# A change to a kernel

A Trainium2 kernel in raw Bass. Each change is traced through the code before it is run; then its result is given, and at the end why.

## The inputs

From the reference program:

~~~python
D_MODEL = 1024
BATCH = 1
SEQ = 512
DEPTH = 2
N_MEM = 256
EPS = 1e-6
MLA_HEADS = 8
MLA_Q_RANK = 384
MLA_KV_RANK = 256
MLA_NOPE = 64
MLA_ROPE = 32
MLA_V = 64
ROPE_BASE = 10000.0
Q_BLOCK = 128
HG_HEADS = 4
HG_KEY = 128
HG_VAL = 128
HG_CHUNK = 64
HG_KW = HG_HEADS * HG_KEY
HG_VW = HG_HEADS * HG_VAL
GM_GROUPS = 4
GM_GROUP_CH = 128
GM_CHUNK = 128
GM_WIDTH = GM_GROUPS * GM_GROUP_CH
X_HEADS = 4
X_HEAD_DIM = D_MODEL // X_HEADS
D_FF = -(-8 * D_MODEL // (3 * 256)) * 256
IN_SIZES = (MLA_Q_RANK, MLA_KV_RANK, MLA_ROPE,
            HG_KW, HG_KW, HG_VW, HG_VW,
            2 * GM_WIDTH,
            3 * D_MODEL)
IN_WIDTH = sum(IN_SIZES)
kernel_name = "hybrid_mla_hgrn2_gmlp_block"
_drawn_inputs = setup_inputs
def setup_inputs(seed: int = 0) -> dict:
    key = jax.random.key(seed)
    ks = iter(jax.random.split(key, 40))
    f32 = jnp.float32
    def w(shape, fan_in):
        return jax.random.normal(next(ks), shape, f32) * fan_in ** -0.5
    def gain(shape):
        return 1.0 + 0.05 * jax.random.normal(next(ks), shape, f32)
    L = DEPTH
    x = jax.random.normal(next(ks), (BATCH, SEQ, D_MODEL), f32)
    mem = jax.random.normal(next(ks), (BATCH, N_MEM, D_MODEL), f32)
    offset = jax.random.randint(next(ks), (BATCH, 1), 0, 1024, dtype=jnp.int32)
    positions = offset + jnp.arange(SEQ, dtype=jnp.int32)[None, :]
    return {
        "x": x, "mem": mem, "positions": positions,
        "mix_norm": gain((L, D_MODEL)),
        "w_in": w((L, D_MODEL, IN_WIDTH), D_MODEL),
        "mla_q_norm": gain((L, MLA_Q_RANK)),
        "mla_w_uq": w((L, MLA_Q_RANK, MLA_HEADS * (MLA_NOPE + MLA_ROPE)), MLA_Q_RANK),
        "mla_kv_norm": gain((L, MLA_KV_RANK)),
        "mla_w_ukv": w((L, MLA_KV_RANK, MLA_HEADS * (MLA_NOPE + MLA_V)), MLA_KV_RANK),
        "hg_lower_bounds": 0.5 * jax.random.normal(next(ks), (L, HG_KW), f32),
        "hg_head_norm": gain((L, HG_VAL)),
        "gm_ln_g": gain((L, GM_WIDTH)),
        "gm_ln_b": 0.02 * jax.random.normal(next(ks), (L, GM_WIDTH), f32),
        "gm_w_s": w((L, GM_GROUPS, GM_CHUNK, GM_CHUNK), GM_CHUNK),
        "gm_b_s": 1.0 + 0.02 * jax.random.normal(next(ks), (L, GM_GROUPS, GM_CHUNK), f32),
        "w_branch_a": w((L, MLA_HEADS * MLA_V, D_MODEL), MLA_HEADS * MLA_V),
        "w_branch_b": w((L, HG_VW, D_MODEL), HG_VW),
        "w_branch_c": w((L, GM_WIDTH, D_MODEL), GM_WIDTH),
        "w_mix_out": w((L, D_MODEL, D_MODEL), D_MODEL),
        "xa_norm": gain((L, D_MODEL)),
        "mem_norm": gain((L, D_MODEL)),
        "xa_w_q": w((L, D_MODEL, D_MODEL), D_MODEL),
        "xa_w_kv": w((L, D_MODEL, 2 * D_MODEL), D_MODEL),
        "xa_w_o": w((L, D_MODEL, D_MODEL), D_MODEL),
        "ffn_norm": gain((L, D_MODEL)),
        "ffn_w_in": w((L, D_MODEL, 2 * D_FF), D_MODEL),
        "ffn_w_out": w((L, D_FF, D_MODEL), D_FF),
        "final_norm": gain((D_MODEL,)),
    }
def setup_inputs(seed=0):
    import zlib
    import numpy as np
    out = dict(_drawn_inputs(seed))
    spreads = {}
    factors = {'mla_q_norm': 8.0,
     'mla_kv_norm': 6.441,
     'hg_lower_bounds': 12.187,
     'gm_ln_g': 3.35,
     'gm_ln_b': 8.0,
     'gm_b_s': 6.175,
     'xa_norm': 8.0,
     'mem_norm': 5.479}
    for name, (base, spread) in spreads.items():
        noise = np.random.default_rng([zlib.crc32(name.encode()), seed]).standard_normal(out[name].shape)
        drawn = base * np.exp(spread * noise) if base else spread * noise
        out[name] = __import__('jax').numpy.asarray(drawn.astype(out[name].dtype))
    for name, factor in factors.items():
        out[name] = (out[name] * factor).astype(out[name].dtype)
    return out
~~~

## The kernel

This version passes the check below. Parts that the changes do not touch are left out, as marked.

~~~python
from contextlib import ExitStack
import numpy as np
import concourse.bass as bass
from concourse import mybir
F32 = mybir.dt.float32
F32R = mybir.dt.float32r
BF16 = mybir.dt.bfloat16
I32 = mybir.dt.int32
ALU = mybir.AluOpType
ACT = mybir.ActivationFunctionType
AX = mybir.AxisListType
P = 128
DM, T, L, NM = 1024, 512, 2, 256
EPS = 1e-6
KT = DM // P
TT = T // P
QR, KVR, NOPE, ROPE, VD, HA = 384, 256, 64, 32, 64, 8
HG, CH = 4, 32
NCH = T // CH
XH, XD = 4, 256
FF = 2816
FT = FF // P
O_CQ, O_CKV = 0, QR
O_KR = O_CKV + KVR
O_HQ = O_KR + ROPE
O_HF, O_HI, O_HG = O_HQ + 512, O_HQ + 1024, O_HQ + 1536
O_GU = O_HQ + 2048
O_GV = O_GU + 512
O_GATE = O_GV + 512
NEG = -1e30
VECS = [("mix_norm", 8, L), ("final_norm", 8, 1), ("xa_norm", 8, L), ("mem_norm", 8, L), ("ffn_norm", 8, L), ("mla_q_norm", 3, L),
        ("mla_kv_norm", 2, L), ("hg_head_norm", 1, L), ("gm_ln_g", 4, L), ("gm_ln_b", 4, L),
        ("hg_lower_bounds", 4, L)]
VROW, VCUR, VN = {}, {}, {}
# ... lines 35 to 39 left out
VROWS, VCOLS = _r, _c
LEVELS = [16, 8, 4, 2, 1]
NL = len(LEVELS)
CUM, SUF = NL, NL + 1
C_ID, C_TRI, C_IDB, C_NEGB, C_SEG = 0, P, 2 * P, 5 * P // 2, 3 * P
C_MASK = C_SEG
C_FREQ = C_MASK + (NL + 1) * CH
CCOLS = C_FREQ + 2
TABLES = 4
# ... lines 49 to 54 left out
    for c0, v in ((C_IDB, np.eye(P)), (C_NEGB, np.where(i[None, :] > i[:, None], NEG, 0.0))):
# ... lines 56 to 61 left out
    freq = (10000.0 ** (-np.arange(0, ROPE, 2) / ROPE)).astype(np.float32)
# ... lines 63 to 65 left out
PART_OF = [(3,), (0, 1), (2,)]
PARTS = 3 * HA // 4
def part(s):
    return s // 3, PART_OF[s % 3]
def key_blocks(blocks):
    return [(kb, [i for i in blocks if i >= kb]) for kb in range(max(blocks) + 1)]
# ... lines 72 to 104 left out
PLAN = plan()
READERS_PLAN = list(PLAN)
# ... lines 107 to 109 left out
UNITS = [s[1:] for s in PLAN if s[0] == "u"]
UNIT_AT = {s: n for n, s in enumerate(UNITS)}
NU = len(UNITS)
FO_KT = [8, 8, 6]
GATES = [u for u in UNITS if u[0][:5] == "gate_"]
GATE_AT = {u: i for i, u in enumerate(GATES)}
Y_OF = [("y_" + u[0][-1], u[1]) for u in GATES]
NS, NR = 4, 3
LEFT_OUT = UNIT_AT[("y_b", 3)]
PLACE = [n + (n >= LEFT_OUT) for n in range(NU)]
assert (NU + 1) % NS == 0 and (NU + 1) % NR == 0
def user(place):
    return place - (place >= LEFT_OUT)
def freed(n):
    places = [PLACE[n] + NS] + ([PLACE[n] + 1 + NS] if PLACE[n] + 1 == LEFT_OUT else [])
    return [user(q) for q in places if q != LEFT_OUT and user(q) < NU]
TOKEN_MAJOR = ("gv", "hi")
PRODUCTS = {"qn": 2, "qr": 2, "kn": 4, "v": TT}
TRANSFERS = {"qn": QR // P, "qr": QR // P, "kn": KVR // P, "v": KVR // P}
def last_of(name, j):
    return ("u", name, j * PRODUCTS[name] + PRODUCTS[name] - 1) if name in PRODUCTS else ("u", name, j)
def shape_of(name, j):
    if name == "cq" or name == "ckv":
        return KT, P
    if name in ("y_a", "y_b", "y_c"):
        return 4, P
    if name in TOKEN_MAJOR:
        return 2, HG * P
    if name in ("qn", "qr"):
        return QR // P, 2 * P
    if name in ("kn", "v"):
        return KVR // P, HA * VD
    if name == "xv":
        return 2, 512
    if name == "fo":
        return FO_KT[j % 3], P
    return KT, P
def build(nc, a, out, known):
# ... lines 148 to 151 left out
    with ExitStack() as ctx:
        sems = {}
        def sem(name):
            if name not in sems:
                sems[name] = ctx.enter_context(nc.semaphore(name))
            return sems[name]
        for e in ("tensor", "vector", "scalar", "gpsimd"):
            sem(e + "_done")
        def did(engine, *step):
            count[engine] = count.get(engine, 0) + 1
            counted["mark"][step] = (engine, phase[0], count[engine])
            return sem(engine + "_done"), 1
        def after(l, *step):
            engine, of, n = mark.get(step, ("tensor", "before", 1))
            s = sem(engine + "_done")
            if of == "before":
                return s, n
            b, t = base.get(engine, 1), total.get(engine, 1)
            if of == "after":
                return s, b + L * t + n
            if phase[0] == "after":
                return s, b + (L - 1) * t + n
            return s, l * t + (b + n)
        def own(l, engine):
            n = count.get(engine, 0)
            s = sem(engine + "_done")
            if phase[0] == "before":
                return s, n
            b, t = base.get(engine, 1), total.get(engine, 1)
            return (s, l * t + (b + n)) if phase[0] == "layer" else (s, b + L * t + n)
        def before(l, *step):
            engine, _, n = mark.get(step, ("tensor", "before", 1))
            b, t = base.get(engine, 1), total.get(engine, 1)
            return sem(engine + "_done"), l * t + max(b + n - t, 1)
        def earlier(l, engine):
            b, t = base.get(engine, 1), total.get(engine, 1)
            return sem(engine + "_done"), l * t + b
        def starts(engine):
            phase[0] = "before"
            count[engine] = 0
        def layers(engine):
            counted["base"][engine] = count[engine]
            phase[0] = "layer"
            count[engine] = 0
        def each_layer(engine):
            for l in range(L):
                count[engine] = 0
                yield l
        def ends(engine):
            counted["total"][engine] = count[engine]
            phase[0] = "after"
            count[engine] = 0
        TILE = 2048
        start = (nc.sbuf_base + 31) // 32 * 32
        def at(name, tile, shape, dt=F32):
            return nc.alloc_sbuf_tensor_at(name, shape, dt, offset=start + int(tile * TILE))
        xT = at("xT", 0, [P, KT, T])
        hH = at("hH", 8, [P, KT, T], F32R)
        hL = at("hL", 16, [P, KT, T], F32R)
        raw = at("raw", 24, [P, NR, 1024])
        wH = at("wH", 30, [P, NS, 1024], F32R)
        wL = at("wL", 38, [P, NS, 1024], F32R)
# ... lines 214 to 216 left out
        ident = at("ident", 51.75, [P, P])
        ones = at("ones", 52, [P, P])
        onesR = at("onesR", 52.25, [P, P], F32R)
        tri = at("tri", 52.5, [P, P])
        identB = at("identB", 52.75, [P, P], BF16)
        negB = at("negB", 52.875, [P, P], BF16)
        vecs = at("vecs", 53, [P, P])
        cur = at("cur", 53.25, [P, 80])
# ... lines 225 to 229 left out
        rkt, mst, rft, freq = columns[:, 0:4], columns[:, 4:8], columns[:, 8:12], columns[:, 12:14]
# ... lines 231 to 235 left out
        RA, RB, RC = B0 + 8, B0 + 16, B0 + 24
# ... lines 237 to 245 left out
        W = RC + 8
# ... lines 247 to 315 left out
        rows = at("rows", W, [P, P])
        lbw = at("lbw", W + 0.25, [P, 8, L * 4])
        xin = at("xin", RA, [P, TT, DM])
        otok = at("otok", W, [P, TT, DM])
        PS = ctx.enter_context(nc.psum_tensor("PS", [P, 8, 512], F32))
        def bank(*step):
            return PS[:, bank_of.get(step, 0), :]
        def heads_of(t, s):
            quad, blocks = part(s)
            return t[:, 2 * quad:2 * quad + 2, blocks[0] * P:(blocks[-1] + 1) * P]
        def col(name, j=0):
            return cur[:, VCUR[name] + j:VCUR[name] + j + 1]
        block = ctx.enter_context(nc.Block())
        def low_done(l, n):
            return sem("weights_low"), l * NU + (n + 1 + NR)
        def source(l, name, j):
            def cols(w, lo, n, k0=0, kt=None):
                rows_ = w.shape[1] if kt is None else kt * P
                return w[bass.ds(l, 1), k0:k0 + rows_, lo:lo + n].rearrange("o (k p) n -> p (o k) n", p=P)
            win = a["w_in"]
            at_in = {"gu": O_GU, "hq": O_HQ, "hf": O_HF, "hg": O_HG, "cq": O_CQ, "ckv": O_CKV,
                     "gate_a": O_GATE, "gate_b": O_GATE + DM, "gate_c": O_GATE + 2 * DM}
            if name in TOKEN_MAJOR:
                return cols(win, O_GV if name == "gv" else O_HI, HG * P, j * 2 * P, 2)
            if name in at_in:
                return cols(win, at_in[name] + j * P, P)
            if name == "kr":
                return cols(win, O_KR, ROPE)
            if name in ("y_a", "y_b", "y_c"):
                return cols(a["w_branch_" + name[-1]], j * P, P)
            if name == "mix":
                return cols(a["w_mix_out"], j * P, P)
            if name == "xk":
                return cols(a["xa_w_kv"], j * P, P)
            if name == "xv":
                return cols(a["xa_w_kv"], DM + (j // 4) * 512, 512, (j % 4) * 2 * P, 2)
            if name == "xq":
                return cols(a["xa_w_q"], j * P, P)
            if name == "xo":
                return cols(a["xa_w_o"], j * P, P)
            if name == "fg":
                return cols(a["ffn_w_in"], j * P, P)
            if name == "fu":
                return cols(a["ffn_w_in"], FF + j * P, P)
            return cols(a["ffn_w_out"], (j // 3) * P, P, sum(FO_KT[:j % 3]) * P, FO_KT[j % 3])
        def quarter(n):
            c = slice(n * DM // 4, (n + 1) * DM // 4)
            return xin[:, :, c], a["x"][0].rearrange("(i p) d -> p i d", p=P)[:, :, c]
        def stored(i, c0, c1):
            return out[0, i * P:(i + 1) * P, c0:c1], otok[:, i, c0:c1]
        def transfers(n):
            return TRANSFERS.get(UNITS[n][0], 1)
        def weights_of(n, t, slots, b=0):
            kt, m = shape_of(*UNITS[n])
            t = t[:, PLACE[n] % slots, :]
            if UNITS[n][0] in ("qn", "kn"):
                t = t[:, 0:kt * m]
                return t.rearrange("p (f e b c) -> p b f e c" if slots == NR else "p (f b e c) -> p b f e c", e=2, b=2, c=NOPE)[:, b]
            if UNITS[n][0] != "kr":
                return t[:, 0:kt * m]
            if slots == NR:
                return t[:, 0:KT * ROPE].rearrange("p (k o c) -> p k o c", o=1, c=ROPE).broadcast_to([P, KT, 4, ROPE])
            return t[:, 0:kt * m].rearrange("p (k g c) -> p k g c", g=4, c=ROPE)
        @block.sync
        def _(sp):
            starts("sync")
            sp.dma_start(*quarter(0)).then_inc(sem("x_in0"), 16)
            sp.dma_start(rows[0:VROWS, :], a["vectors"]).then_inc(sem("vectors_in"), 16)
            sp.dma_start(*quarter(1)).then_inc(sem("x_in1"), 16)
            sp.sem_inc(sem("weights_low"), NR)
            layers("sync")
            for l in each_layer("sync"):
                for n, (name, j) in enumerate(UNITS):
                    kt, m = shape_of(name, j)
                    sp.wait_ge(*low_done(l, user(PLACE[n] - NR)))
                    if (name, j) == ("cq", 0) or name in ("qn", "qr", "kn", "v"):
                        sp.sem_inc(sem("cq_slot_free"), 1)
                    into = sem(f"raw_in{PLACE[n] % NR}")
                    if name == "kr":
                        m = ROPE
                    dst = raw[:, PLACE[n] % NR, 0:kt * m].rearrange("p (k n) -> p k n", k=kt)
                    if name in ("v", "kn"):
                        c0 = NOPE if name == "v" else 0
                        src = a["mla_w_ukv"][bass.ds(l, 1)].rearrange("o (k p) (h c) -> p (o k) h c", p=P, c=NOPE + VD)
                        dst = dst.rearrange("p k (h c) -> p k h c", c=VD)
                        for k in range(kt):
                            sp.dma_start(dst[:, k], src[:, k, :, c0:c0 + VD]).then_inc(into, 16)
                    elif name == "qn":
                        src = a["mla_w_uq"][bass.ds(l, 1)].rearrange("o (k p) (h c) -> p (o k) h c", p=P, c=NOPE + ROPE)
                        dst = dst.rearrange("p k (h c) -> p k h c", c=NOPE)
                        for k in range(kt):
                            sp.dma_start(dst[:, k], src[:, k, 4 * j:4 * j + 4, 0:NOPE]).then_inc(into, 16)
                    elif name == "qr":
                        src = a["mla_w_uq"][bass.ds(l, 1)].rearrange("o (k p) (h c) -> p (o k) h c", p=P, c=NOPE + ROPE)
                        dst = dst.rearrange("p k (h c) -> p k h c", c=ROPE)
                        for k in range(kt):
                            sp.dma_start(dst[:, k], src[:, k, :, NOPE:NOPE + ROPE]).then_inc(into, 16)
                    else:
                        sp.dma_start(dst, source(l, name, j)).then_inc(into, 16)
            ends("sync")
            for i in range(TT - 1):
                sp.wait_ge(*after(None, "otok", i, 0))
                sp.wait_ge(*after(None, "otok", i, 1))
                sp.dma_start(*stored(i, 0, DM)).then_inc(sem("out_stored"), 16)
            sp.wait_ge(*after(None, "otok", TT - 1, 1))
            sp.dma_start(*stored(TT - 1, 512, DM)).then_inc(sem("out_stored"), 16)
        def raw_in(l, n):
            s = PLACE[n] % NR
            same = [q for q in range(NU) if PLACE[q] % NR == s]
            return sem(f"raw_in{s}"), l * 16 * sum(map(transfers, same)) + 16 * sum(transfers(q) for q in same if q <= n)
        @block.gpsimd
        def _(pool):
            starts("gpsimd")
            nc.gpsimd.memset(ones[:], 1.0).then_inc(*did("gpsimd", "ones_set"))
            layers("gpsimd")
            ends("gpsimd")
        @block.tensor
        def _(pe):
# ... lines 434 to 436 left out
            def take(l, step, reader, keep=False, held=None):
                b = 7 if keep else turn[0] % 7
                turn[0] += not keep
                if fresh[b]:
                    pe.wait_ge(*before(l, *last_reader.get(b, ("x0", 0))))
                elif readers[b] and held is not None:
                    held.append(readers[b])
                elif readers[b]:
                    pe.wait_ge(*after(l, *readers[b]))
                fresh[b] = False
                readers[b] = reader
                counted["bank"][step] = b
                return PS[:, b, :]
            def last_of_each(l, held):
                for e in ("scalar", "vector"):
                    steps = [x for x in held if mark.get(x, ("",))[0] == e]
                    if steps:
                        pe.wait_ge(*after(l, *max(steps, key=lambda x: mark[x][2])))
            def busy(n):
                for _ in range(n):
                    nc.tensor.matmul(PS[:, 7, 0:P], ones[:], ones[:], start=True, stop=True)
            def sum_of_squares(l, o, *step):
                pe.wait_ge(*after(l, "sum_lo", *step))
                nc.tensor.matmul(o, onesR[:], sumH[:], start=True, stop=False)
                nc.tensor.matmul(o, onesR[:], sumL[:], start=False, stop=True).then_inc(*did("tensor", *step))
            pe.wait_ge(*after(None, "ones_set"))
            busy(9)
            pe.wait_ge(sem("ident_in"), 16)
            for kt in range(KT):
                if kt == 2:
                    busy(8)
                b = take(None, ("x_t", kt), ("x0", kt))
                if kt % 2 == 0:
                    pe.wait_ge(sem(f"x_in{kt // 2}"), 16)
                for i in range(TT):
                    last = nc.tensor.transpose(b[:, i * P:(i + 1) * P], xin[:, i, kt * P:(kt + 1) * P], ident[:])
                last.then_inc(*did("tensor", "x_t", kt))
                if kt == 0:
                    b = take(None, ("vecs_t",), ("vecs",))
                    pe.wait_ge(sem("vectors_in"), 16)
                    nc.tensor.transpose(b[:, 0:VROWS], rows[0:VROWS, :], ident[0:VROWS, 0:VROWS]).then_inc(*did("tensor", "vecs_t"))
            busy(2)
            pe.wait_ge(*after(None, "x0", 4))
            layers("tensor")
            BEGUN = {"xo": KT // 2, "y_a": 2}
            def unit(l, name, j, begin=False):
                n = UNIT_AT[(name, j)]
                s = PLACE[n] % NS
                kts, m = shape_of(name, j)
                first = (name, j) == UNITS[0]
                if first:
                    pe.wait_ge(*after(l, "hi", n))
                else:
                    pe.wait_ge(*low_done(l, n))
                def product(o, xh, xl, first=True, last=True, key=None, k0=0, ks=None):
                    for k in ks or range(kts):
                        if key:
                            pe.wait_ge(*after(l, *key(k)))
                        w0, w1 = wH[:, s, k * m:(k + 1) * m], wL[:, s, k * m:(k + 1) * m]
                        nc.tensor.matmul(o, w0, xh(k0 + k), start=(first and k == 0), stop=False)
                        nc.tensor.matmul(o, w0, xl(k0 + k), start=False, stop=False)
                        ins = nc.tensor.matmul(o, w1, xh(k0 + k), start=False, stop=(last and k == kts - 1))
                    return ins
                def in_two(xh, xl, key):
                    if begin:
                        return product(take(l, me, ("ev", name, j)), xh, xl, key=key, ks=range(BEGUN[name]))
                    return product(PS[:, counted["bank"][me], :], xh, xl, key=key, ks=range(BEGUN[name], kts))
# ... lines 504 to 514 left out
                elif name in TOKEN_MAJOR:
                    if j == 0:
                        tm_banks[:] = [take(l, (name, i), (name + "_ev", i)) for i in range(TT)]
                    if name == "gv":
                        pe.wait_ge(sem("mix_h_ready"), l * KT + kts * (j + 1))
                    passes = [((hH, wH), (hL, wH)), ((hH, wL),)] if first else [((hH, wH), (hL, wH), (hH, wL))]
                    for q, some in enumerate(passes):
                        if q:
                            pe.wait_ge(*low_done(l, n))
                        for i in range(TT):
                            for k in range(kts):
# ... lines 526 to 566 left out
                    ins = product(take(l, me, ("ev", name, j)), tile(mgH), tile(mgL), key=key)
                elif name == "xk":
                    key = (lambda k: ("m_lo", k)) if j == 0 else None
                    ins = product(take(l, me, ("ev", name, j))[:, 0:NM], tile(mH), tile(mL), key=key)
# ... lines 571 to 583 left out
                    ins = in_two(tile(xoH), tile(xoL), key) if j < 2 else product(take(l, me, ("ev", name, j)), tile(xoH), tile(xoL), key=key)
# ... lines 585 to 842 left out
        def _(act):
            starts("scalar")
            act.dma_start(ident[:], a["consts"][:, C_ID:C_ID + P]).then_inc(sem("ident_in"), 16)
            act.dma_start(*quarter(2)).then_inc(sem("x_in2"), 16)
            act.dma_start(*quarter(3)).then_inc(sem("x_in3"), 16)
            for t, c0 in ((tri[:], C_TRI), (freq, C_FREQ), (identB[:].bitcast(F32), C_IDB), (negB[:].bitcast(F32), C_NEGB)):
                act.dma_start(t, a["consts"][:, c0:c0 + t.shape[-1]]).then_inc(sem("tables_in"), 16)
            def high(l, which, j, gain_):
                nc.scalar.activation(hH[:, j, :], xT[:, j, :], ACT.Copy, scale=gain_).then_inc(*did("scalar", "h_hi", which, j))
            def square_of(l, which, j):
                nc.scalar.activation(sqs[:] if j == 0 else sq[:, j % 2, :], xT[:, j, :], ACT.Square)\
                    .then_inc(*did("scalar", "sq", which, j))
            def x_in(kt):
                act.wait_ge(*after(None, "x_t", kt))
                nc.scalar.activation(xT[:, kt, :], bank("x_t", kt), ACT.Copy).then_inc(*did("scalar", "x0", kt))
            def high_in(kt):
                act.wait_ge(*after(None, "x0", kt))
                if kt == 0:
                    act.wait_ge(*after(None, "vecs"))
                high(None, "start", kt, vecs[:, VROW["mix_norm"] + kt:VROW["mix_norm"] + kt + 1])
            nc.scalar.preload_act_table_set("silu_and_others")
            x_in(0)
            high_in(0)
            high_in(1)
            x_in(2)
            layers("scalar")
            def split(l, n):
                act.wait_ge(*raw_in(l, n))
                if PLACE[n] >= NS:
                    nm, j = UNITS[user(PLACE[n] - NS)]
                    act.wait_ge(*after(l, *last_of(nm, j)))
                else:
                    act.wait_ge(*before(l, "u", *UNITS[user(PLACE[n] - NS + NU + 1)]))
                if UNITS[n][0] in ("qn", "kn"):
                    nc.scalar.activation(weights_of(n, wH, NS, 1), weights_of(n, raw, NR, 1), ACT.Copy)
                nc.scalar.activation(weights_of(n, wH, NS), weights_of(n, raw, NR), ACT.Copy).then_inc(*did("scalar", "hi", n))
            def residual(l, j, which, last_unit):
                act.wait_ge(*after(l, "ev", last_unit, j))
                if which != "mix" or j < 2:
                    high(l, which, j, col({"mix": "mix_norm", "xa": "xa_norm", "ffn": "ffn_norm"}[which], j))
                if j >= 3:
                    act.wait_ge(*after(l, "sqs", which, j - 2))
                square_of(l, which, j)
            def sum_high(l, total, *step):
                act.wait_ge(*after(l, *total))
                nc.scalar.activation(sumH[:], sqs[:], ACT.Copy).then_inc(*did("scalar", "sum_hi", *step))
            def root(l, which):
                sum_high(l, ("sqs", which), "nrm", which)
                act.wait_ge(*after(l, "nrm", which))
                nc.scalar.activation(rh[:], bank("nrm", which), ACT.Sqrt, scale=1.0 / DM, bias=EPS).then_inc(*did("scalar", "std", which))
            for l in each_layer("scalar"):
                split(l, 0)
                act.wait_ge(*before(l, "ev", "fo", 3))
                act.wait_ge(*after(None, "x0", 2))
                act.wait_ge(*after(None, "x0", 3))
                for k in (2, 3):
                    high(l, "mix_last", k, col("mix_norm", k))
                split(l, 1)
                act.wait_ge(*earlier(l, "vector"))
                act.wait_ge(*after(None, "x0", KT - 1))
                for k in (4, 5):
                    high(l, "mix_last", k, col("mix_norm", k))
                split(l, 2)
                for k in (6, 7):
                    high(l, "mix_last", k, col("mix_norm", k))
                split(l, 3)
                act.dma_start(gws[:], a["gm_w_s"][bass.ds(l, 1)].rearrange("o g t s -> t (o g) s")).then_inc(sem("gws_in"), 16)
                act.dma_start(gbs[:].rearrange("p g t -> p (g t)"),
                              a["gm_b_s"].rearrange("l g t -> l (g t)")[bass.ds(l, 1), :].broadcast_to([P, T]))\
                    .then_inc(sem("gbs_in"), 16)
                act.dma_start(mask[:].rearrange("p n t -> p (n t)"), a["consts"][:, C_MASK:C_MASK + (NL + 1) * CH]).then_inc(sem("mask_in"), 16)
                act.dma_start(pos[:], a["positions"].broadcast_to([P, T])).then_inc(sem("pos_in"), 16)
                for k in range(KT):
                    if k >= 3:
                        act.wait_ge(*after(l, "sqs", "mix_last", k - 2))
                    square_of(l, "mix_last", k)
                for step in READERS_PLAN:
                    kind = step[0]
                    if kind == "u":
                        name, j = step[1:]
                        n = UNIT_AT[(name, j)]
                        me = ("u", name, j)
                        for q in freed(n):
                            split(l, q)
                        if name == "gu":
                            act.wait_ge(*after(l, "sc", name, j))
                            nc.scalar.activation(gu[:, j, :], gu[:, j, :], ACT.Gelu).then_inc(*did("scalar", "ev", name, j))
                        elif name in TOKEN_MAJOR:
                            if j == 3:
                                for i in range(TT):
                                    act.wait_ge(*after(l, *((name + "_t", i) if i < TT - 1 else me)))
                                    if name == "gv":
                                        if i == 0:
# ... lines 936 to 1160 left out
                act.wait_ge(*after(None, "ev", "fo", kt) if kt >= 2 else (sem("mix_h_ready"), L * KT + kt + 1))
# ... lines 1162 to 1169 left out
            for i in range(TT):
                act.wait_ge(*after(None, "out_t", i, 0))
                nc.scalar.activation(otok[:, i, 0:512], bank("out_t", i, 0), ACT.Copy, scale=rft[:, i:i + 1]).then_inc(*did("scalar", "otok", i, 0))
            act.wait_ge(*own(None, "scalar"))
            act.dma_start(*stored(TT - 1, 0, 512)).then_inc(sem("out_stored"), 16)
            act.wait_ge(sem("out_stored"), 16 * (TT + 1))
        @block.vector
        def _(dve):
            starts("vector")
            V = nc.vector
            dve.wait_ge(*after(None, "ones_set"))
            V.tensor_copy(onesR[:], ones[:]).then_inc(*did("vector", "onesR"))
            dve.wait_ge(*after(None, "vecs_t"))
            V.tensor_copy(vecs[:, 0:VROWS], bank("vecs_t")[:, 0:VROWS]).then_inc(*did("vector", "vecs"))
            dve.wait_ge(*after(None, "vecs"))
            V.tensor_copy(cur[:, VCUR["mix_norm"]:VCUR["mix_norm"] + KT], vecs[:, VROW["mix_norm"]:VROW["mix_norm"] + KT])\
                .then_inc(*did("vector", "cur", "start"))
            def low_x(l, which, j, hi, gain_):
                dve.wait_ge(*after(l, "h_hi", hi, j))
                V.scalar_tensor_tensor(out=hL[:, j, :], in0=xT[:, j, :], scalar=gain_, in1=hH[:, j, :].bitcast(F32),
                                       op0=ALU.mult, op1=ALU.subtract)\
                    .then_inc(*((sem("mix_h_ready"), 1) if which == "mix" else did("vector", "h_lo", which, j)))
            def add_square(l, which, j, sq_of, last=False):
                if j < 1:
                    return
                dve.wait_ge(*after(l, "sq", sq_of, j))
                dve.wait_ge(*own(l, "vector"))
                V.tensor_tensor(sqs[:], sqs[:], sq[:, j % 2, :], ALU.add).then_inc(
                    *(did("vector", "sqs", which) if last else did("vector", "sqs", which, j)))
            def x_in(kt):
                dve.wait_ge(*after(None, "x_t", kt))
                V.tensor_copy(xT[:, kt, :], bank("x_t", kt)).then_inc(*did("vector", "x0", kt))
            def low_in(kt):
                low_x(None, "mix", kt, "start", vecs[:, VROW["mix_norm"] + kt:VROW["mix_norm"] + kt + 1])
            x_in(1)
            low_in(0)
            low_in(1)
            for kt in range(3, KT):
                x_in(kt)
            layers("vector")
            def residual(l, name, j, which, step):
                dve.wait_ge(*after(l, *step))
                V.tensor_tensor(xT[:, j, :], xT[:, j, :], bank(*step) if name != "fo" else bank("fo", j), ALU.add)\
                    .then_inc(*did("vector", "ev", name, j))
                g = {"mix": "mix_norm", "xa": "xa_norm", "ffn": "ffn_norm"}[which]
                for k in ([j - 1] if j and name != "fo" else []) + ([KT - 1] if j == KT - 1 and which != "mix" else []):
                    low_x(l, which, k, which, col(g, k))
                    add_square(l, which, k, which, last=(k == KT - 1))
            def normed(l, me, dst, src, scale):
                V.tensor_tensor(dst, src, scale, ALU.mult).then_inc(*did("vector", *me))
            def low(l, dst, src, hi, waits, *step):
                dve.wait_ge(*after(l, *waits))
                V.tensor_tensor(dst, src, hi.bitcast(F32), ALU.subtract).then_inc(*did("vector", *step))
            def sum_low(l, *step):
                low(l, sumL[:], sqs[:], sumH[:], ("sum_hi",) + step, "sum_lo", *step)
# ... lines 1225 to 1242 left out
                    return V.tensor_scalar(red_, red_, 3.1415925, -3.1415925, ALU.min, ALU.max)
                raise ValueError(k)
            def weight_low(l, n):
                dve.wait_ge(*after(l, "hi", n))
                if UNITS[n][0] in ("qn", "kn"):
                    V.tensor_tensor(weights_of(n, wL, NS, 1), weights_of(n, raw, NR, 1), weights_of(n, wH, NS, 1).bitcast(F32), ALU.subtract)
                V.tensor_tensor(weights_of(n, wL, NS), weights_of(n, raw, NR), weights_of(n, wH, NS).bitcast(F32), ALU.subtract)\
                    .then_inc(sem("weights_low"), 1)
            for l in each_layer("vector"):
                dve.wait_ge(*earlier(l, "vector"))
                weight_low(l, 0)
                for k in (2, 3):
                    low_x(l, "mix", k, "mix_last", col("mix_norm", k))
                weight_low(l, 1)
                for k in (4, 5):
                    low_x(l, "mix", k, "mix_last", col("mix_norm", k))
                weight_low(l, 2)
                for k in (6, 7):
                    low_x(l, "mix", k, "mix_last", col("mix_norm", k))
                weight_low(l, 3)
                for name, k, ll in VECS:
                    if name not in ("mix_norm", "final_norm", "hg_lower_bounds"):
                        V.tensor_copy(cur[:, VCUR[name]:VCUR[name] + k], vecs[:, bass.ds(l * k + VROW[name], k)])\
                            .then_inc(*did("vector", "cur", name))
                for step in READERS_PLAN:
                    kind = step[0]
# ... lines 1269 to 1276 left out
                    elif kind == "lb":
                        R = VROW["hg_lower_bounds"]
# ... lines 1279 to 1328 left out
                            dve.wait_ge(sem("tables_in"), 16 * TABLES)
# ... lines 1330 to 1337 left out
                        dve.wait_ge(sem("tables_in"), 16 * TABLES)
# ... lines 1339 to 1536 left out
                            V.tensor_copy(cur[:, VCUR["mix_norm"]:VCUR["mix_norm"] + KT], vecs[:, bass.ds(l * KT + (VROW["mix_norm"] + KT), KT)])\
# ... lines 1538 to 1670 left out
                            for k in ([j - 1] if j else []) + ([FT - 1] if j == FT - 1 else []):
                                low(l, fL[:, k, :], fm[:, k % 2, :], fH[:, k, :], ("f_hi", k), "f_lo", k)
                    if kind == "u":
                        for q in freed(UNIT_AT[step[1:]]):
                            weight_low(l, q)
            ends("vector")
            dve.wait_ge(*after(None, "std", "final"))
            V.reciprocal(rft, rft).then_inc(*did("vector", "rstd", "final"))
# ... lines 1679 to 1683 left out
def kernel(**inputs):
# ... lines 1685 to 1690 left out
    for _ in range(3):
        nc = bacc.Bacc("TRN2", target_bir_lowering=False, num_devices=1, dynamic_dma_scratch_size=1024)
        a = {name: nc.dram_tensor("in_" + name, v.shape, mybir.dt.from_np(v.dtype), kind="ExternalInput").ap()
             for name, v in arrays.items()}
        out = nc.dram_tensor("out", (1, T, DM), F32, kind="ExternalOutput").ap()
# ... lines 1696 to 1699 left out
~~~

## The check

Each version is built for the chip and then run in the instruction-level simulator with its race detector on. The run must end, and the outputs must be finite and agree with the reference within bounds. A version can fail by a data race, a semaphore race, a deadlock, NaN or inf, wrong values, a read of memory that it has not written, or a refusal by the build. The simulator fills memory that was never written with NaN and refuses most reads of bytes that still belong to an earlier tile.

## Change 1, to the kernel above

~~~diff
--- before.py
+++ after.py
@@ -120,9 +120,6 @@
 assert (NU + 1) % NS == 0 and (NU + 1) % NR == 0
 def user(place):
     return place - (place >= LEFT_OUT)
-def freed(n):
-    places = [PLACE[n] + NS] + ([PLACE[n] + 1 + NS] if PLACE[n] + 1 == LEFT_OUT else [])
-    return [user(q) for q in places if q != LEFT_OUT and user(q) < NU]
 TOKEN_MAJOR = ("gv", "hi")
 PRODUCTS = {"qn": 2, "qr": 2, "kn": 4, "v": TT}
 TRANSFERS = {"qn": QR // P, "qr": QR // P, "kn": KVR // P, "v": KVR // P}
@@ -318,6 +315,7 @@
         xin = at("xin", RA, [P, TT, DM])
         otok = at("otok", W, [P, TT, DM])
         PS = ctx.enter_context(nc.psum_tensor("PS", [P, 8, 512], F32))
+        X_BANK = [0, 1, 6, 0, 1, 7, 6, 0]
         def bank(*step):
             return PS[:, bank_of.get(step, 0), :]
         def heads_of(t, s):
@@ -328,6 +326,15 @@
         block = ctx.enter_context(nc.Block())
         def low_done(l, n):
             return sem("weights_low"), l * NU + (n + 1 + NR)
+        def high_done(l, n):
+            return sem("weights_high"), l * NU + (n + 1)
+        def next_splits(l, n):
+            places = [PLACE[n] + NS] + ([PLACE[n] + 1 + NS] if PLACE[n] + 1 == LEFT_OUT else [])
+            after_it = [(l, q) if q <= NU else (l + 1, q - NU - 1) for q in places if q != LEFT_OUT]
+            return [(ll, user(q)) for ll, q in after_it if ll < L]
+        X_BY = ["scalar", "vector"] * (KT // 2)
+        def x_copied(kt):
+            return sem("x_by_" + X_BY[kt]), kt // 2 + 1
         def source(l, name, j):
             def cols(w, lo, n, k0=0, kt=None):
                 rows_ = w.shape[1] if kt is None else kt * P
@@ -381,7 +388,6 @@
             starts("sync")
             sp.dma_start(*quarter(0)).then_inc(sem("x_in0"), 16)
             sp.dma_start(rows[0:VROWS, :], a["vectors"]).then_inc(sem("vectors_in"), 16)
-            sp.dma_start(*quarter(1)).then_inc(sem("x_in1"), 16)
             sp.sem_inc(sem("weights_low"), NR)
             layers("sync")
             for l in each_layer("sync"):
@@ -412,6 +418,11 @@
                             sp.dma_start(dst[:, k], src[:, k, :, NOPE:NOPE + ROPE]).then_inc(into, 16)
                     else:
                         sp.dma_start(dst, source(l, name, j)).then_inc(into, 16)
+                    if l == 0 and n == 0:
+                        sp.dma_start(*quarter(1)).then_inc(sem("x_in1"), 16)
+                    if l == 0 and n == 1:
+                        sp.dma_start(*quarter(2)).then_inc(sem("x_in2"), 16)
+                        sp.dma_start(*quarter(3)).then_inc(sem("x_in3"), 16)
             ends("sync")
             for i in range(TT - 1):
                 sp.wait_ge(*after(None, "otok", i, 0))
@@ -462,30 +473,26 @@
             pe.wait_ge(*after(None, "ones_set"))
             busy(9)
             pe.wait_ge(sem("ident_in"), 16)
-            for kt in range(KT):
-                if kt == 2:
-                    busy(8)
-                b = take(None, ("x_t", kt), ("x0", kt))
+            def x_transposed(kt, b):
                 if kt % 2 == 0:
                     pe.wait_ge(sem(f"x_in{kt // 2}"), 16)
                 for i in range(TT):
-                    last = nc.tensor.transpose(b[:, i * P:(i + 1) * P], xin[:, i, kt * P:(kt + 1) * P], ident[:])
-                last.then_inc(*did("tensor", "x_t", kt))
-                if kt == 0:
-                    b = take(None, ("vecs_t",), ("vecs",))
-                    pe.wait_ge(sem("vectors_in"), 16)
-                    nc.tensor.transpose(b[:, 0:VROWS], rows[0:VROWS, :], ident[0:VROWS, 0:VROWS]).then_inc(*did("tensor", "vecs_t"))
-            busy(2)
-            pe.wait_ge(*after(None, "x0", 4))
+                    last = nc.tensor.transpose(PS[:, b, i * P:(i + 1) * P], xin[:, i, kt * P:(kt + 1) * P], ident[:])
+                last.then_inc(sem("x_turned"), 1)
+            x_transposed(0, X_BANK[0])
+            pe.wait_ge(sem("vectors_in"), 16)
+            nc.tensor.transpose(PS[:, 6, 0:VROWS], rows[0:VROWS, :], ident[0:VROWS, 0:VROWS]).then_inc(sem("vectors_turned"), 1)
+            x_transposed(1, X_BANK[1])
+            busy(8)
             layers("tensor")
             BEGUN = {"xo": KT // 2, "y_a": 2}
             def unit(l, name, j, begin=False):
                 n = UNIT_AT[(name, j)]
                 s = PLACE[n] % NS
                 kts, m = shape_of(name, j)
-                first = (name, j) == UNITS[0]
+                first = l == 0 and (name, j) == UNITS[0]
                 if first:
-                    pe.wait_ge(*after(l, "hi", n))
+                    pe.wait_ge(*high_done(l, n))
                 else:
                     pe.wait_ge(*low_done(l, n))
                 def product(o, xh, xl, first=True, last=True, key=None, k0=0, ks=None):
@@ -515,9 +522,28 @@
                 elif name in TOKEN_MAJOR:
                     if j == 0:
                         tm_banks[:] = [take(l, (name, i), (name + "_ev", i)) for i in range(TT)]
+                    if first:
+                        for k in range(kts):
+                            pe.wait_ge(sem("mix_h_ready"), k + 1)
+                            for i in range(TT):
+                                for x_ in (hH, hL):
+                                    nc.tensor.matmul(tm_banks[i], x_[:, k, i * P:(i + 1) * P], wH[:, s, k * m:(k + 1) * m],
+                                                     start=(k == 0 and x_ is hH), stop=False)
+                        for kt in (2, 3):
+                            x_transposed(kt, X_BANK[kt])
+                        pe.wait_ge(*low_done(l, n))
+                        for i in range(TT):
+                            for k in range(kts):
+                                ins = nc.tensor.matmul(tm_banks[i], hH[:, k, i * P:(i + 1) * P], wL[:, s, k * m:(k + 1) * m], start=False, stop=False)
+                        ins.then_inc(*did("tensor", *me))
+                        for kt in range(4, KT):
+                            if kt >= 6:
+                                pe.wait_ge(*x_copied(kt - 4))
+                            x_transposed(kt, X_BANK[kt])
+                        return
                     if name == "gv":
                         pe.wait_ge(sem("mix_h_ready"), l * KT + kts * (j + 1))
-                    passes = [((hH, wH), (hL, wH)), ((hH, wL),)] if first else [((hH, wH), (hL, wH), (hH, wL))]
+                    passes = [((hH, wH), (hL, wH), (hH, wL))]
                     for q, some in enumerate(passes):
                         if q:
                             pe.wait_ge(*low_done(l, n))
@@ -843,39 +869,29 @@
         def _(act):
             starts("scalar")
             act.dma_start(ident[:], a["consts"][:, C_ID:C_ID + P]).then_inc(sem("ident_in"), 16)
-            act.dma_start(*quarter(2)).then_inc(sem("x_in2"), 16)
-            act.dma_start(*quarter(3)).then_inc(sem("x_in3"), 16)
-            for t, c0 in ((tri[:], C_TRI), (freq, C_FREQ), (identB[:].bitcast(F32), C_IDB), (negB[:].bitcast(F32), C_NEGB)):
-                act.dma_start(t, a["consts"][:, c0:c0 + t.shape[-1]]).then_inc(sem("tables_in"), 16)
             def high(l, which, j, gain_):
                 nc.scalar.activation(hH[:, j, :], xT[:, j, :], ACT.Copy, scale=gain_).then_inc(*did("scalar", "h_hi", which, j))
             def square_of(l, which, j):
                 nc.scalar.activation(sqs[:] if j == 0 else sq[:, j % 2, :], xT[:, j, :], ACT.Square)\
                     .then_inc(*did("scalar", "sq", which, j))
             def x_in(kt):
-                act.wait_ge(*after(None, "x_t", kt))
-                nc.scalar.activation(xT[:, kt, :], bank("x_t", kt), ACT.Copy).then_inc(*did("scalar", "x0", kt))
+                act.wait_ge(sem("x_turned"), kt + 1)
+                nc.scalar.activation(xT[:, kt, :], PS[:, X_BANK[kt], :], ACT.Copy).then_inc(sem("x_by_scalar"), 1)
             def high_in(kt):
-                act.wait_ge(*after(None, "x0", kt))
+                act.wait_ge(*x_copied(kt))
                 if kt == 0:
                     act.wait_ge(*after(None, "vecs"))
                 high(None, "start", kt, vecs[:, VROW["mix_norm"] + kt:VROW["mix_norm"] + kt + 1])
-            nc.scalar.preload_act_table_set("silu_and_others")
-            x_in(0)
-            high_in(0)
-            high_in(1)
-            x_in(2)
-            layers("scalar")
             def split(l, n):
                 act.wait_ge(*raw_in(l, n))
                 if PLACE[n] >= NS:
                     nm, j = UNITS[user(PLACE[n] - NS)]
                     act.wait_ge(*after(l, *last_of(nm, j)))
-                else:
-                    act.wait_ge(*before(l, "u", *UNITS[user(PLACE[n] - NS + NU + 1)]))
+                elif l:
+                    act.wait_ge(*after(l - 1, "u", *UNITS[user(PLACE[n] - NS + NU + 1)]))
                 if UNITS[n][0] in ("qn", "kn"):
                     nc.scalar.activation(weights_of(n, wH, NS, 1), weights_of(n, raw, NR, 1), ACT.Copy)
-                nc.scalar.activation(weights_of(n, wH, NS), weights_of(n, raw, NR), ACT.Copy).then_inc(*did("scalar", "hi", n))
+                nc.scalar.activation(weights_of(n, wH, NS), weights_of(n, raw, NR), ACT.Copy).then_inc(sem("weights_high"), 1)
             def residual(l, j, which, last_unit):
                 act.wait_ge(*after(l, "ev", last_unit, j))
                 if which != "mix" or j < 2:
@@ -890,22 +906,32 @@
                 sum_high(l, ("sqs", which), "nrm", which)
                 act.wait_ge(*after(l, "nrm", which))
                 nc.scalar.activation(rh[:], bank("nrm", which), ACT.Sqrt, scale=1.0 / DM, bias=EPS).then_inc(*did("scalar", "std", which))
+            nc.scalar.preload_act_table_set("silu_and_others")
+            x_in(0)
+            high_in(0)
+            split(0, 0)
+            high_in(1)
+            layers("scalar")
             for l in each_layer("scalar"):
-                split(l, 0)
-                act.wait_ge(*before(l, "ev", "fo", 3))
-                act.wait_ge(*after(None, "x0", 2))
-                act.wait_ge(*after(None, "x0", 3))
-                for k in (2, 3):
-                    high(l, "mix_last", k, col("mix_norm", k))
-                split(l, 1)
-                act.wait_ge(*earlier(l, "vector"))
-                act.wait_ge(*after(None, "x0", KT - 1))
-                for k in (4, 5):
-                    high(l, "mix_last", k, col("mix_norm", k))
-                split(l, 2)
-                for k in (6, 7):
-                    high(l, "mix_last", k, col("mix_norm", k))
-                split(l, 3)
+                if l == 0:
+                    act.wait_ge(*after(None, "cur", "start"))
+                    split(0, 1)
+                    for kt in range(2, KT, 2):
+                        x_in(kt)
+                        high(l, "mix_last", kt, col("mix_norm", kt))
+                        act.wait_ge(*x_copied(kt + 1))
+                        high(l, "mix_last", kt + 1, col("mix_norm", kt + 1))
+                        if kt < 6:
+                            split(0, kt // 2 + 1)
+                    for t, c0 in ((tri[:], C_TRI), (freq, C_FREQ), (identB[:].bitcast(F32), C_IDB), (negB[:].bitcast(F32), C_NEGB)):
+                        act.dma_start(t, a["consts"][:, c0:c0 + t.shape[-1]]).then_inc(sem("tables_in"), 16)
+                else:
+                    act.wait_ge(*after(l - 1, "ev", "fo", 3))
+                    for k in (2, 3):
+                        high(l, "mix_last", k, col("mix_norm", k))
+                    act.wait_ge(*earlier(l, "vector"))
+                    for k in range(4, KT):
+                        high(l, "mix_last", k, col("mix_norm", k))
                 act.dma_start(gws[:], a["gm_w_s"][bass.ds(l, 1)].rearrange("o g t s -> t (o g) s")).then_inc(sem("gws_in"), 16)
                 act.dma_start(gbs[:].rearrange("p g t -> p (g t)"),
                               a["gm_b_s"].rearrange("l g t -> l (g t)")[bass.ds(l, 1), :].broadcast_to([P, T]))\
@@ -922,8 +948,8 @@
                         name, j = step[1:]
                         n = UNIT_AT[(name, j)]
                         me = ("u", name, j)
-                        for q in freed(n):
-                            split(l, q)
+                        for ll, q in next_splits(l, n):
+                            split(ll, q)
                         if name == "gu":
                             act.wait_ge(*after(l, "sc", name, j))
                             nc.scalar.activation(gu[:, j, :], gu[:, j, :], ACT.Gelu).then_inc(*did("scalar", "ev", name, j))
@@ -1179,8 +1205,8 @@
             V = nc.vector
             dve.wait_ge(*after(None, "ones_set"))
             V.tensor_copy(onesR[:], ones[:]).then_inc(*did("vector", "onesR"))
-            dve.wait_ge(*after(None, "vecs_t"))
-            V.tensor_copy(vecs[:, 0:VROWS], bank("vecs_t")[:, 0:VROWS]).then_inc(*did("vector", "vecs"))
+            dve.wait_ge(sem("vectors_turned"), 1)
+            V.tensor_copy(vecs[:, 0:VROWS], PS[:, 6, 0:VROWS]).then_inc(*did("vector", "vecs"))
             dve.wait_ge(*after(None, "vecs"))
             V.tensor_copy(cur[:, VCUR["mix_norm"]:VCUR["mix_norm"] + KT], vecs[:, VROW["mix_norm"]:VROW["mix_norm"] + KT])\
                 .then_inc(*did("vector", "cur", "start"))
@@ -1197,15 +1223,13 @@
                 V.tensor_tensor(sqs[:], sqs[:], sq[:, j % 2, :], ALU.add).then_inc(
                     *(did("vector", "sqs", which) if last else did("vector", "sqs", which, j)))
             def x_in(kt):
-                dve.wait_ge(*after(None, "x_t", kt))
-                V.tensor_copy(xT[:, kt, :], bank("x_t", kt)).then_inc(*did("vector", "x0", kt))
+                dve.wait_ge(sem("x_turned"), kt + 1)
+                V.tensor_copy(xT[:, kt, :], PS[:, X_BANK[kt], :]).then_inc(sem("x_by_vector"), 1)
             def low_in(kt):
                 low_x(None, "mix", kt, "start", vecs[:, VROW["mix_norm"] + kt:VROW["mix_norm"] + kt + 1])
             x_in(1)
             low_in(0)
             low_in(1)
-            for kt in range(3, KT):
-                x_in(kt)
             layers("vector")
             def residual(l, name, j, which, step):
                 dve.wait_ge(*after(l, *step))
@@ -1243,23 +1267,22 @@
                     return V.tensor_scalar(red_, red_, 3.1415925, -3.1415925, ALU.min, ALU.max)
                 raise ValueError(k)
             def weight_low(l, n):
-                dve.wait_ge(*after(l, "hi", n))
+                dve.wait_ge(*high_done(l, n))
                 if UNITS[n][0] in ("qn", "kn"):
                     V.tensor_tensor(weights_of(n, wL, NS, 1), weights_of(n, raw, NR, 1), weights_of(n, wH, NS, 1).bitcast(F32), ALU.subtract)
                 V.tensor_tensor(weights_of(n, wL, NS), weights_of(n, raw, NR), weights_of(n, wH, NS).bitcast(F32), ALU.subtract)\
                     .then_inc(sem("weights_low"), 1)
             for l in each_layer("vector"):
                 dve.wait_ge(*earlier(l, "vector"))
-                weight_low(l, 0)
-                for k in (2, 3):
+                if l == 0:
+                    weight_low(0, 0)
+                    weight_low(0, 1)
+                for k in range(2, KT):
+                    if l == 0 and k % 2 == 0:
+                        x_in(k + 1)
                     low_x(l, "mix", k, "mix_last", col("mix_norm", k))
-                weight_low(l, 1)
-                for k in (4, 5):
-                    low_x(l, "mix", k, "mix_last", col("mix_norm", k))
-                weight_low(l, 2)
-                for k in (6, 7):
-                    low_x(l, "mix", k, "mix_last", col("mix_norm", k))
-                weight_low(l, 3)
+                    if l == 0 and k in (3, 5):
+                        weight_low(0, k // 2 + 1)
                 for name, k, ll in VECS:
                     if name not in ("mix_norm", "final_norm", "hg_lower_bounds"):
                         V.tensor_copy(cur[:, VCUR[name]:VCUR[name] + k], vecs[:, bass.ds(l * k + VROW[name], k)])\
@@ -1671,8 +1694,8 @@
                             for k in ([j - 1] if j else []) + ([FT - 1] if j == FT - 1 else []):
                                 low(l, fL[:, k, :], fm[:, k % 2, :], fH[:, k, :], ("f_hi", k), "f_lo", k)
                     if kind == "u":
-                        for q in freed(UNIT_AT[step[1:]]):
-                            weight_low(l, q)
+                        for ll, q in next_splits(l, UNIT_AT[step[1:]]):
+                            weight_low(ll, q)
             ends("vector")
             dve.wait_ge(*after(None, "std", "final"))
             V.reciprocal(rft, rft).then_inc(*did("vector", "rstd", "final"))
~~~

### Trace

1. Hunks in order.
 - `freed` goes. `X_BANK = [0, 1, 6, 0, 1, 7, 6, 0]`, `high_done` (`weights_high`), `next_splits`, `X_BY` and `x_copied` (`x_by_scalar`, `x_by_vector`) come in.
 - Sync: x quarters 1 to 3 move behind the loads of units 0 and 1.
 - Tensor: transposes 0 and 1 and the vectors use fixed banks 0, 1, 6 and `x_turned`/`vectors_turned`. Transposes 2 to 7 move inside the first unit of layer 0.
 - Scalar: table loads move later; `x_in`, `high_in` and `split` change semaphores; the layer head is split by `l == 0`.
 - Vector: `x_in` and `weight_low` change semaphores; the copies of tiles 3, 5 and 7 move into layer 0's loop.

2. Raw ring on sync. Units 0, 1, 2 ask `weights_low` for 1, 2, 3, and `sp.sem_inc(sem("weights_low"), NR)` gives 3. Unit 3 asks for 4, after `weight_low(0, 0)`. Quarter 1 leaves after unit 0, and quarters 2 and 3 after unit 1, all before that wait. No load is stuck behind a consumer of x.

3. Does the start deadlock? Tensor turns tile 0 (`x_turned` 1), the vectors, and tile 1 (2). Scalar copies tile 0 (`x_by_scalar` 1), makes `hH` 0 after `vecs`, splits unit 0, and makes `hH` 1 after `x_by_vector` 1. Vector copies tile 1, then `low_in(0)` and `low_in(1)` take `mix_h_ready` to 1 and 2. The first unit waits for exactly 1 and 2, then turns tiles 2 and 3. Its low pass waits for `weights_low` 4, given by `weight_low(0, 0)`, which needs only `weights_high` 1. Vector's `weight_low(0, 1)` needs `weights_high` 2, and scalar splits unit 1 before waiting for tile 2. The chain advances.

4. Later tiles: scalar `x_in(4)` wants `x_turned` 5, and vector `x_in(5)` wants 6. Tile 6 waits `x_copied(2)`, `x_by_scalar` 2; tile 7 waits `x_copied(3)`, `x_by_vector` 2. Both counts come from copies of tiles 2 and 3, which precede. Splits 2 and 3 fall after tiles 3 and 5 on scalar, with their vector halves at k = 3 and 5. No cycle.

5. Bank reuse by the transposes. Bank 6 held the vectors: `mix_h_ready` 1 implies `h_hi` 0, which waited for `vecs`. Bank 0 for tile 3: `h_hi` 0 waited for `x_copied(0)`. Bank 1 for tile 4: `h_hi` 1 waited for `x_copied(1)`, behind `mix_h_ready` 2. Bank 7 for tile 5 was written only by `busy`, on the same engine. Bank 6 for tile 6 and bank 0 for tile 7 have the explicit waits of step 4. These reuses are closed.

6. Do the four `tm_banks` avoid 0, 1, 6, 7? The start value and any per-layer reset of `turn` are in lines left out. The old prelude made nine takes, and its wait on `x0` 4 fits banks 2 to 5; `X_BANK` fits the same set. Whether the removed takes shift this cannot be read here, so no verdict is drawn.

7. Layer 1 weights. `next_splits` maps places beyond `NU` to `(l + 1, q - NU - 1)` and drops `ll == L`. `split` with `PLACE[n] < NS` and `l = 1` waits for the last user of that slot in layer 0 through `after(l - 1, ...)`. Scalar and vector iterate the same list, so `weights_high` and `weights_low` climb in unit order. `first` now demands `l == 0`, so layer 1 uses `low_done` and `mix_h_ready` 12 for its first unit. Closed.

8. Counts per layer. The layer-0-only copies and splits use separate semaphores, and both layers issue the same six `h_hi` marks, so `after` arithmetic stays equal across layers.

9. Same-engine neighbours on scalar. The prelude's tile 0 goes `x_in(0)`, then `high_in(0)`, which begins `act.wait_ge(*x_copied(kt))`: scalar waits for its own copy. In the layer the added pair is
 `x_in(kt)`
 `high(l, "mix_last", kt, col("mix_norm", kt))`.
 `x_in(2)` waits `x_turned` 3, then issues an activation writing `xT[:, 2, :]`, incrementing `x_by_scalar` to 2. The next scalar instruction is an activation reading `xT[:, 2, :]` over all 512 columns. `high` contains no wait, and `x_copied(2)` is not waited on by scalar. The wait that covered tile 2, `act.wait_ge(*after(None, "x0", 2))`, was removed with the old block. The later `act.wait_ge(*x_copied(kt + 1))` comes after the read and concerns vector's count.

10. Does queue order close it? ScalarE's queue is FIFO, which settles issue. The Bass rules say same-engine waits are often required because pipelines are deep. The Trainium skill's page "VectorE: DVE Perf Modes" reports stale reads for consecutive same-engine dependent operations without a semaphore on VectorE, including a ScalarE accumulator output used as the next operation's scale. It does not state that a ScalarE tensor write is visible to the next ScalarE read. The kernel itself waits for own results at `high_in(0)`, `dve.wait_ge(*own(l, "vector"))` and `dve.wait_ge(*after(None, "vecs"))`. So the write and read of `xT[:, 2, :]` are left unordered, and the same holds at kt = 4 and kt = 6.

11. Vector's counterpart: `x_in(3)` writes `xT` tile 3, and `low_x` for k = 3 reads it after `h_hi` 3, which scalar issued after `x_copied(3)`. That loop back through scalar orders it. For k = 2, vector waits `h_hi` 2, itself the instruction that races.

12. Table and mask loads. `tri`, `freq`, `identB` and `negB` are loaded later, but printed readers wait for `16 * TABLES`. The `gws`, `mask` and `pos` loads follow scalar's wait on `x_copied(7)` in layer 0, by which time all transposes out of `xin` are done. Nothing opens there.

13. Weighing: the start-up chain, bank reuse and weight ring hold on the printed lines, with `turn` unreadable. The fault met first, on every schedule, is the scalar copy of tile 2 followed directly by scalar's read of it with no semaphore between them. The forecast is a data race on `xT`, reported at the first layer's `high` for tile 2. The chance of passing rests on a detector that would treat one engine's back-to-back activations as ordered.

Verdict before the run: it fails with a data race (chance of passing: 17 in 100).

### Result

The version failed with a data race.

~~~text
RaceCondition: Single-core race (core 0)
READ(xT_49) without proper synchronization with prior op WRITE(xT_49) which is Activation instruction #7, but this READ is only synchronized with Activation instructions through #5.
Prior Instruction I-13351 : ACT Activation wait:S[x_turned]>=3 out=[dt.float32@xT_49_set+1024:[[4096, 128], [1, 512]]] in=[dt.float32@PS_set+3072:[[4096, 128], [1, 512]], 0, 1, 0] func=ActivationFunctionType.Copy  update:S[x_by_scalar]++1
Current Instruction I-13352 : ACT Activation out=[dt.float32r@hH_50_set+1024:[[4096, 128], [1, 512]]] in=[dt.float32@xT_49_set+1024:[[4096, 128], [1, 512]], 0, dt.float32@cur_65_set+2:[[80, 128], [1, 1]], 0] func=ActivationFunctionType.Copy  update:S[scalar_done]++1
~~~

## Trying a fix

Step 9 found this fault. Activation #7, I-13351, is `x_in(2)` and raises `x_by_scalar`; I-13352 is `high` for tile 2, synchronized only through #5. A repair needs `x_copied(kt)` between them; this one loop line covers tiles 2, 4 and 6, and `high_in` already has it.

~~~diff
--- before.py
+++ after.py
@@ -919,4 +919,5 @@
                     for kt in range(2, KT, 2):
                         x_in(kt)
+                        act.wait_ge(*x_copied(kt))
                         high(l, "mix_last", kt, col("mix_norm", kt))
                         act.wait_ge(*x_copied(kt + 1))
~~~

For tiles 2, 4 and 6, `x_copied(kt)` asks `x_by_scalar` for 2, 3 and 4, exactly what the copy just issued supplies, so the read of `xT` is ordered and no cycle appears. No count changes. The remaining risk is a fault the race hid: the banks from `turn`, whose start value is left out, or a left-out reader of a removed mark. Banks 2 to 5 fit the old waits, so a pass is likely. Chance of passing: 85 in 100.

The patched version passed the check.

The run confirms that the one added wait clears the race and that no second fault shows in the simulator; the patched version was not run on a chip. The patch cures the fault: the copy's own increment orders the read at tiles 2, 4 and 6. It adds no wait beyond these three pairs and keeps every part of the change. The forecast's remark on the banks from `turn` rests on left-out lines, as it says.

## Why change 1 failed

The rule comes from the message: the check did not take ScalarE's queue order as ordering a write before the read behind it; a wait or an explicit drain is needed. Before the change, `act.wait_ge(*after(None, "x0", 2))` stood ahead of `high`. On a chip the harm is not settled by this run: the Trainium skill's page "VectorE: DVE Perf Modes" measures stale same-engine reads on VectorE and for a ScalarE accumulator output used as the next operation's `scale`, and this pair was run in the simulator only.

The trace in hindsight. The forecast was right; steps 9 and 10 decided it. One number is false. Step 7 says "`mix_h_ready` 12 for its first unit"; the code gives `l * KT + kts * (j + 1)` with l = 1, KT = 8, kts = 2 and j = 0, which is 10. Step 6 rests on left-out lines for `turn`, and step 12's claim about the readers of the tables partly does. The patched version passes, so the doubt about `tm_banks` and the start-up chain is settled for the simulator. The printed loop leaves the same gap at kt = 4 and kt = 6, though the run stopped at kt = 2.

To carry over. When a write and a later read of the same bytes share one engine's queue, as the copy and `high` do on ScalarE, check that a wait or an explicit drain between them implies that the write has completed. It may be a wait on the write's own increment, or on one that another engine raises after waiting for it. Look again when a removed block held that wait.
